# A change to a kernel

A Trainium2 kernel in raw Bass. Each change is traced through the code before it is run; then its result is given, and at the end why.

## The inputs

From the reference program:

~~~python
D_MODEL = 1024
BATCH = 1
SEQ = 1024
DEPTH = 1
DEC_BATCH = 1
DEC_SEQ = 32
PAST_LEN = 128
CHUNK = 64
HEAD_DIM = 64
D_CONV = D_MODEL // 2
CONV_W = 3
SWA_HEADS = 8
SWA_KV = 2
WINDOW = 128
DSA_HEADS = 8
DSA_KV = 2
TOPK_MAX = 256
IDX_HEADS = 4
IDX_DIM = 64
QBLK = 128
D_FF = 2816
FFN_CONV_W = 3
EPS = 1e-6
NEG = -1e30
SCALE = HEAD_DIM ** -0.5
IDX_SCALE = IDX_DIM ** -0.5
SPLIT_SIZES = [D_CONV, D_CONV, D_CONV,
               SWA_HEADS * HEAD_DIM, SWA_KV * HEAD_DIM, SWA_KV * HEAD_DIM,
               DSA_HEADS * HEAD_DIM, DSA_KV * HEAD_DIM, DSA_KV * HEAD_DIM,
               IDX_HEADS * IDX_DIM, IDX_DIM, IDX_HEADS,
               D_MODEL, D_MODEL, D_MODEL]
SPLIT_POINTS = [int(v) for v in np.cumsum(SPLIT_SIZES)[:-1]]
P_IN = int(sum(SPLIT_SIZES))
kernel_name = 'hybrid_streaming_encoder_step'
_drawn_inputs = setup_inputs
def setup_inputs(seed: int = 0) -> dict:
    key = jax.random.key(seed)
    ks = jax.random.split(key, 24)
    def nrm(k, shape, scale):
        return jax.random.normal(k, shape, jnp.float32) * scale
    swa_cache = min(WINDOW, PAST_LEN)
    return {
        'x_prompt': nrm(ks[0], (BATCH, SEQ, D_MODEL), 1.0),
        'x_sample': nrm(ks[1], (DEC_BATCH, DEC_SEQ, D_MODEL), 1.0),
        'state_conv_a': nrm(ks[2], (DEPTH, DEC_BATCH, CONV_W - 1, D_CONV), 0.5),
        'cache_swa_k': nrm(ks[3], (DEPTH, DEC_BATCH, swa_cache, SWA_KV, HEAD_DIM), 1.0),
        'cache_swa_v': nrm(ks[4], (DEPTH, DEC_BATCH, swa_cache, SWA_KV, HEAD_DIM), 1.0),
        'cache_dsa_k': nrm(ks[5], (DEPTH, DEC_BATCH, PAST_LEN, DSA_KV, HEAD_DIM), 1.0),
        'cache_dsa_v': nrm(ks[6], (DEPTH, DEC_BATCH, PAST_LEN, DSA_KV, HEAD_DIM), 1.0),
        'cache_idx_k': nrm(ks[7], (DEPTH, DEC_BATCH, PAST_LEN, IDX_DIM), 1.0),
        'state_ffn_conv': nrm(ks[8], (DEPTH, DEC_BATCH, FFN_CONV_W - 1, D_FF), 1.0),
        'norm_mix': 1.0 + nrm(ks[9], (DEPTH, D_MODEL), 0.1),
        'w_in': nrm(ks[10], (DEPTH, D_MODEL, P_IN), D_MODEL ** -0.5),
        'conv_a': nrm(ks[11], (DEPTH, CONV_W, D_CONV), 0.5),
        'w_a_out': nrm(ks[12], (DEPTH, D_CONV, D_MODEL), D_CONV ** -0.5),
        'attn_sinks': nrm(ks[13], (DEPTH, SWA_HEADS), 0.5),
        'w_swa_o': nrm(ks[14], (DEPTH, SWA_HEADS * HEAD_DIM, D_MODEL), (SWA_HEADS * HEAD_DIM) ** -0.5),
        'w_dsa_o': nrm(ks[15], (DEPTH, DSA_HEADS * HEAD_DIM, D_MODEL), (DSA_HEADS * HEAD_DIM) ** -0.5),
        'w_out': nrm(ks[16], (DEPTH, D_MODEL, D_MODEL), D_MODEL ** -0.5),
        'norm_ffn': 1.0 + nrm(ks[17], (DEPTH, D_MODEL), 0.1),
        'w_gate': nrm(ks[18], (DEPTH, D_MODEL, D_FF), D_MODEL ** -0.5),
        'w_up': nrm(ks[19], (DEPTH, D_MODEL, D_FF), D_MODEL ** -0.5),
        'conv_ffn': nrm(ks[20], (DEPTH, FFN_CONV_W, D_FF), 0.5),
        'w_down': nrm(ks[21], (DEPTH, D_FF, D_MODEL), D_FF ** -0.5),
        'norm_final': 1.0 + nrm(ks[22], (D_MODEL,), 0.1),
    }
def setup_inputs(seed=0):
    import zlib
    import numpy as np
    out = dict(_drawn_inputs(seed))
    spreads = {}
    factors = {'attn_sinks': 45.146}
    for name, (base, spread) in spreads.items():
        noise = np.random.default_rng([zlib.crc32(name.encode()), seed]).standard_normal(out[name].shape)
        drawn = base * np.exp(spread * noise) if base else spread * noise
        out[name] = __import__('jax').numpy.asarray(drawn.astype(out[name].dtype))
    for name, factor in factors.items():
        out[name] = (out[name] * factor).astype(out[name].dtype)
    return out
~~~

## The kernel

This version passes the check below. Parts that the changes do not touch are left out, as marked.

~~~python
from contextlib import ExitStack, contextmanager
import concourse.bass as bass
from concourse import mybir
ALU = mybir.AluOpType
# ... lines 5 to 10 stand in the diff
SEQ, DEC = 1024, 32
TOK = SEQ + DEC
BANK = 512
NB = 3
PIECE = TOK // NB
NT = SEQ // P
D_CONV = 512
CT = D_CONV // P
HD = 64
NH, NKV = 8, 2
NJ = NH // NKV
# ... lines 22 to 29 left out
NEG = -1e30
TAKEN = -3.0e38
SCALE = HD ** -0.5
C_AB, C_AC, C_AX = 0, 512, 1024
# ... lines 34 to 36 left out
C_G = 3396
J_IDX = 0
J_A = J_IDX + 4
J_GA = J_A + 3 * CT
J_B = J_GA + KT + 2
# ... lines 42 to 49 stand in the diff
for _g in FFN_GROUPS:
    J_FFN.append(_n)
# ... lines 52 to 54 left out
V_NORM, V_CA, V_CF = 0, KT, KT + 3 * CT
V_NF = V_CF + 3 * FT
# ... lines 57 to 59 left out
N_CA, N_CF = 0, 4 * CT
N_COLS = N_CF + 4 * FT
# ... lines 62 to 71 stand in the diff
UNITS = KT // 2
STEPS_W = 1 + NT * NKV * 2
EARLY_UNITS = (UNITS, UNITS - 1)
def units_before(y):
    rest = len(LATE_GATES) * NB * UNITS - sum(EARLY_UNITS)
    return sum(EARLY_UNITS) + rest * max(y, 0) // STEPS_W
def pieces_of(y):
    first = 0 if y == 0 else units_before(y) // UNITS
    return range(first, units_before(y + 1) // UNITS)
def evicted(n):
    return n // 2 + n % 2
def apart(eng):
    eng.nop(nofuse=True)
class Steps:
    def __init__(self, eng, sem):
        self.eng, self.sem, self.n, self.marked = eng, sem, 0, 0
    def mark(self, instruction):
        instruction.then_inc(self.sem, 1)
        self.n, self.marked = self.n + 1, self.marked + 1
        return instruction
    def wait(self, mark=None):
        back = 0 if mark is None else self.marked - mark
        self.eng.wait_ge(self.sem, self.n if back == 0 else self.n - back)
# ... lines 95 to 101 left out
def build(nc, ins, outs):
    with ExitStack() as ctx:
        def sem(name):
            return ctx.enter_context(nc.semaphore(name))
        base = (nc.sbuf_base + 63) // 64 * 64
        UNIT = 4 * TOK
        def place(name, shape, dt, units, extra=0):
            return nc.alloc_sbuf_tensor_at(name, shape, dt, offset=base + int(units * UNIT) + extra)
        H_HI = place("h_hi", [P, KT, TOK], F32R, 0)
        X2 = place("residual", [P, KT, TOK], F32, 0)
        H_LO = place("h_lo", [P, KT, TOK], F32R, 8)
        G_HI = place("h2_hi", [P, KT, TOK], F32R, 8)
        XG = place("y_columns", [P, KT, TOK], F32, 8)
        MACC = place("merge_sum", [P, KT, TOK], F32, 16)
        M_HI = place("merged_hi", [P, KT, TOK], F32R, 16)
# ... lines 117 to 133 left out
        Q_LO = place("q_lo", [P, NJ, TOK], F32R, 30)
        O_HI = place("attn_hi", [P, NJ, TOK], F32R, 24)
# ... lines 136 to 141 stand in the diff
        F_LO = place("ffn_lo", [P, KT, TOK], F32R, 34)
        V_IN = place("vector_rows", [P, P], F32, 34)
        S_IN = place("state_rows", [P, P], F32, 34, 512)
        T0 = place("t0", [P, TOK + 4], F32, 42)
        T1 = place("t1", [P, TOK + 4], F32, 42, 4256)
        U = place("conv_in", [P, TOK + 4], F32, 42, 2 * 4256)
        T3 = place("t3", [P, TOK + 4], F32, 42, 3 * 4256)
# ... lines 149 to 156 left out
        PT_S = place("probs_t_sample", [P, 2, BANK], F32, 38, 8192)
# ... lines 158 to 160 left out
        LATE = place("late_gates", [P, 2, NB, PIECE], F32, 38, 16384 + 2048)
# ... lines 162 to 167 left out
        RAW = place("w_raw", [P, 2, KT, P], F32, 0, wbase)
        WHI = place("w_hi", [P, 2, KT, P], F32R, 0, wbase + 8192)
        WLO = place("w_lo", [P, 2, KT, P], F32R, 0, wbase + 16384)
        top = wbase + 24576
        fixed = {}
        def keep(name, cols, rows=P):
# ... lines 174 to 182 left out
        MASKW = keep("mask_window", 2 * P)
        MASK_S = keep("mask_sample", PAST + DEC)
# ... lines 185 to 198 left out
        PS = ctx.enter_context(nc.psum_tensor("ps", [P, 8, BANK], F32))
        raw_full = [sem("raw_full0"), sem("raw_full1")]
        hi_ready, lo_ready = sem("hi_ready"), sem("lo_ready")
        job_done = sem("job_done")
        taken = [sem("taken0"), sem("taken1")]
# ... lines 204 to 208 left out
        rows_t, rows_out = sem("rows_t"), sem("rows_out")
        side_in = [sem("side_in_idx"), sem("side_in_b"), sem("side_in_c")]
        stored = [sem("stored_idx"), sem("stored_b"), sem("stored_c")]
# ... lines 212 to 215 left out
        sum_ready, m_hi, m_lo = sem("sum_ready"), sem("m_hi"), sem("m_lo")
        q_hi = sem("q_hi")
        s_done, masked, negated, exp_done = sem("s_done"), sem("masked"), sem("negated"), sem("exp_done")
# ... lines 219 to 224 stand in the diff
        xr_in = [sem(f"xr_in{k}") for k in range(NT // 2 + 1)]
# ... lines 226 to 238 left out
        w_in = ins["w_in"][0].rearrange("(k p) n -> p k n", p=P)
        w_a = ins["w_a_out"][0].rearrange("(k p) n -> p k n", p=P)
        w_b = ins["w_swa_o"][0].rearrange("(g j d) n -> g d j n", g=NKV, d=HD)
        w_c = ins["w_dsa_o"][0].rearrange("(g j d) n -> g d j n", g=NKV, d=HD)
# ... lines 243 to 248 left out
        def x_rows(i):
# ... lines 250 to 255 stand in the diff
            return PS[0:rows, NB * k:NB * k + NB, 0:PIECE]
        def tokens(ap):
            return ap.rearrange("p (b n) -> p b n", b=NB)
        def tile_at(buf, j):
            return buf[:, bass.ds(j, 1), :].rearrange("p a (b n) -> p (a b) n", b=NB)
        def pairs(kind, first):
            x, q, o = first
            out = []
            for i in [NT] + list(range(NT)):
                sample = i == NT
                window = kind == "window"
                for g in range(1 if sample else NKV):
                    for half in range(1 if sample else 2):
# ... lines 269 to 272 left out
                        else:
# ... lines 274 to 276 left out
                            if window and i > 0:
                                mask = MASKW[:, :]
# ... lines 279 to 285 stand in the diff
                        chunks = [list(range(a, min(a + size, blocks))) for a in range(0, blocks, size)]
                        out.append(dict(x=x, i=i, g=g, half=half, sample=sample, window=window, n=n,
# ... lines 288 to 293 left out
        WINDOW, _next = pairs("window", (0, 0, 0))
        SPARSE, _next = pairs("sparse", _next)
# ... lines 296 to 305 left out
        def front(ps, y):
            found = [p for z, p in enumerate(ps) if z - p["ahead"] == y]
            return found[0] if found else None
# ... lines 309 to 311 left out
        def scores_of(pair, h):
# ... lines 313 to 322 stand in the diff
        X_BATCHES = [(0, 2), (2, 4), (4, 6), (6, NT + 1)]
# ... lines 324 to 336 left out
        def _(sp):
# ... lines 338 to 353 left out
            def free(n0, i, k):
                sp.wait_ge(lo_ready, n0 + 2 * i + k - 2)
                apart(sp)
            def load(k, dst_src):
                for dst, src in dst_src:
                    sp.dma_start(dst, src).then_inc(raw_full[k], 16)
            def plain(k, src, tiles=KT):
                half = tiles // 2
                return [(RAW[:, k, 0:half, :], src[:, 0:half]), (RAW[:, k, half:tiles, :], src[:, half:tiles])]
# ... lines 363 to 371 left out
            def gate_loads(n0, gate, split):
                with sp.Fori(0, KT) as j:
                    free(n0, j, 0)
                    load(0, plain(0, w_in[:, :, bass.ds(j * P + (C_G + gate * D), P)]))
                    free(n0, j, 1)
                    load(1, split(j))
            def head_rows(w):
                return lambda j: [(RAW[HD * g:HD * (g + 1), 1, 0:NJ, :], w[g, :, :, bass.ds(j * P, P)])
                                  for g in range(NKV)]
# ... lines 381 to 400 left out
            with sp.Fori(0, len(LATE_GATES) // 2) as i:
                for k in range(2):
                    free(J_WG, i, k)
# ... lines 404 to 410 stand in the diff
            load(1, plain(1, columns(w_o, P)))
            sp.wait_ge(job_done, J_WO - 1)
# ... lines 413 to 438 left out
        def _(pool):
            step = Steps(pool, pool_step)
            def load(dst, src, s):
                pool.dma_start(dst, src).then_inc(s, 16)
# ... lines 443 to 456 left out
            def split(n0, i, k):
                pool.wait_ge(hi_ready, n0 + 2 * i + k)
                nc.gpsimd.tensor_tensor(WLO[:, k, :, :], RAW[:, k, :, :], WHI[:, k, :, :].bitcast(F32),
                                        ALU.subtract).then_inc(lo_ready, 1)
            def gates(n0):
                with pool.Fori(0, KT) as j:
                    split(n0, j, 1)
                    split(n0, j + 1, 0)
# ... lines 465 to 487 left out
            def normalise(pair):
                pool.wait_ge(inverse, 2 * pair["x"] + 2)
                p = probs_of(pair, 0)
                inv = stat[:, pair["ub"], 5, 0:1].broadcast_to([P, pair["n"]])
                nc.gpsimd.tensor_tensor(p, p, inv, ALU.mult).then_inc(probs[0], 1)
# ... lines 493 to 523 left out
            pool.wait_ge(job_done, J_GB + 1)
# ... lines 525 to 538 stand in the diff
            pool.wait_ge(rb_ready, 3)
            at = 0
# ... lines 541 to 549 left out
            for at, width, o_p, o_s in ((N_CA, CT, 2, 9), (N_CF, FT, 8, 15)):
                for s, o in ((0, o_p), (1, o_s)):
                    a = at + 2 * s * width
                    pool.dma_start(tile_rows(outs[o][0, 0]), rows[a:a + 2 * width, :]).then_inc(states_out, 16)
            pool.wait_ge(stored[0], 32)
            pool.wait_ge(stored[1], 16 * 6)
            pool.wait_ge(stored[2], 16 * 4)
# ... lines 557 to 580 stand in the diff
                last = nc.tensor.transpose(out, in_, IDENT[p0:p0 + r, p0:p0 + r])
# ... lines 582 to 644 left out
            def gates(n0, hi, lo, ready, count):
                with pe.Fori(0, KT) as j:
                    project(n0, j, 0, H_HI, H_LO)
                    pe.wait_ge(ready, count)
                    project(n0, j, 1, hi, lo, tiles=CT)
# ... lines 650 to 654 left out
            def late_gates():
                for q in range(len(LATE_GATES) * NB):
# ... lines 657 to 661 left out
                    for t in range(KT):
# ... lines 663 to 666 left out
                        if t == KT - 1:
# ... lines 668 to 677 stand in the diff
                    n = rows_of(i)
                    transpose(PS[0:n, 6 + r % 2, (i - a) * P:(i - a + 1) * P],
                              src[:, i * P:i * P + n], rows_t if i == b - 1 else None)
            def attention_jobs(n0, side, r_c, k_tiles):
# ... lines 682 to 697 left out
                project(n0, 2, 1, H_HI, H_LO)
# ... lines 699 to 706 stand in the diff
                    pe.wait_ge(masked, 2 * max(x - 2, 0) + 2)
                elif not pair["window"]:
                    pe.wait_ge(masked, 2 * (x - 1) + h + 1)
                if pair["sample"]:
                    pe.wait_ge(staged, 5 if pair["window"] else 7)
                    rows = slice(HD * h, HD * (h + 1))
# ... lines 713 to 737 left out
            def pv(pair, c):
                q, g = pair["q"] + c, pair["g"]
# ... lines 740 to 746 stand in the diff
                for at, b in enumerate(pair["chunks"][c]):
# ... lines 748 to 774 stand in the diff
                    pt(pair, 0)
                    fill(units - units // 2)
                    if y > 0:
                        pv(ps[y - 1], len(ps[y - 1]["chunks"]) - 1)
# ... lines 779 to 784 stand in the diff
                last = ps[-1]
# ... lines 786 to 797 stand in the diff
                    pe.wait_ge(xr_out, i)
                    r = rows_of(i)
                    for j in range(KT):
# ... lines 801 to 807 stand in the diff
                    project(J_WO, i, k, M_HI, M_LO)
# ... lines 809 to 855 left out
        def _(act):
            def copy(out, in_):
                return nc.scalar.activation(out, in_, ACT.Copy)
            def split(n0, i, k):
                act.wait_ge(raw_full[k], 32 * (n0 // 2 + i + k))
                if not (isinstance(i, int) and n0 + 2 * i + k <= 2):
                    act.wait_ge(job_done, n0 + 2 * i + k - 2)
                copy(WHI[:, k, :, :], RAW[:, k, :, :]).then_inc(hi_ready, 1)
            def following(n0, i, k):
                split(n0, i, 1) if k == 0 else split(n0, i + 1, 0)
            def done(n0, i, k):
                act.wait_ge(job_done, n0 + 2 * i + k)
# ... lines 868 to 955 left out
            def late_gate(q):
# ... lines 957 to 961 left out
                if q == 0:
                    act.wait_ge(stored[1], 16 * 6)
                if p == 0 and w >= 2:
                    act.wait_ge(taken[w % 2], evicted(J_WG + w - 2))
# ... lines 966 to 982 stand in the diff
                if n0 == J_B:
                    act.wait_ge(stored[0], 32)
                copy(tokens(K_T[:, :]), group(0))
                copy(tokens(K_HI[:, :]), group(0)).then_inc(q_hi, 1)
# ... lines 987 to 1017 left out
            def exp(pair, h):
                x, ub = pair["x"], pair["ub"]
                act.wait_ge(negated, 2 * x + (2 if pair["window"] else h + 1))
                p = probs_of(pair, h)
                nc.scalar.activation(p, p, ACT.Exp, bias=stat[:, ub, 1, h:h + 1],
                                     accum_out=stat[:, ub, 2, h:h + 1]).then_inc(exp_done, 1)
                if h == 1 and pair["window"]:
                    act.wait_ge(sink_shift, x + 1)
                    nc.scalar.activation(stat[:, ub, 4, :], stat[:, ub, 3, :], ACT.Exp).then_inc(sink_exp, 1)
            def normalise(pair, h):
                act.wait_ge(inverse, 2 * pair["x"] + h + 1)
                p = probs_of(pair, h)
                nc.scalar.activation(p, p, ACT.Copy, scale=stat[:, pair["ub"], 5, h:h + 1]).then_inc(probs[h], 1)
            def pt_high(pair, c):
# ... lines 1032 to 1038 left out
                else:
                    n = 2 * P * len(pair["chunks"][c])
                    copy(PT_HI[:, q % 2, 0:n], PS[:, 4 + q % 2, 0:n]).then_inc(pt_hi, 1)
            def output(pair):
                act.wait_ge(pv_done, pair["q"] + len(pair["chunks"]))
                for g in groups_of(pair):
# ... lines 1045 to 1051 stand in the diff
                normalise(ps[0], 1)
# ... lines 1053 to 1083 stand in the diff
                act.wait_ge(xr_t, i + 1)
                src = PS[:, 6:8, :].rearrange("p b (j t) -> p (b j) t", t=P)
                copy(X2[:, :, i * P:i * P + r], src[:, :, 0:r]).then_inc(xr_out, 1)
# ... lines 1087 to 1154 left out
        def _(dve):
            step = Steps(dve, vector_step)
            V_ = nc.vector
            def split(n0, i, k):
                dve.wait_ge(hi_ready, n0 + 2 * i + k)
                V_.tensor_tensor(WLO[:, k, :, :], RAW[:, k, :, :], WHI[:, k, :, :].bitcast(F32),
                                 ALU.subtract).then_inc(lo_ready, 1)
            def following(n0, i, k):
                split(n0, i, 1) if k == 0 else split(n0, i + 1, 0)
            def done(n0, i, k):
                dve.wait_ge(job_done, n0 + 2 * i + k)
# ... lines 1166 to 1247 left out
            def score(i):
                return MASK[:, SEL_AT[i]:SEL_AT[i] + (i + 1) * P] if i < NT else MASK_S[:, :]
# ... lines 1250 to 1266 left out
            def select(*work):
                after = {}
                for r in range(max(rounds for _, rounds in work)):
                    for find in (True, False):
                        for slot, (i, rounds) in enumerate(work):
# ... lines 1272 to 1276 left out
                            else:
                                step.wait()
                            apart(dve)
                            step.mark(V_.max(top, s) if find else V_.match_replace(s, top, s, TAKEN))
# ... lines 1281 to 1288 stand in the diff
                                 PS[:, NB * k:NB * k + 2, 0:PIECE],
# ... lines 1290 to 1313 left out
            for m in range(3 * CT):
# ... lines 1315 to 1328 left out
                V_.tensor_tensor(T1[:, SEQ:TOK], T3[:, SEQ + 2:TOK + 2], T0[:, SEQ:TOK],
                                 ALU.mult).then_inc(a_sum, 1)
# ... lines 1331 to 1337 stand in the diff
                            select(*before)
                        if later:
# ... lines 1340 to 1359 stand in the diff
                    dve.wait_ge(q_hi, heads + n + 1)
                    V_.tensor_tensor(out, group(k), high.bitcast(F32), ALU.subtract).then_inc(taken[k], 1)
# ... lines 1362 to 1398 left out
                    V_.tensor_tensor_reduce(out=out, in0=scores_of(pair, h), in1=pair["mask"], scale=SCALE,
                                            scalar=-3.4e38, op0=ALU.add, op1=ALU.max,
                                            accum_out=top).then_inc(masked, 1)
# ... lines 1402 to 1448 left out
            def output(pair):
                dve.wait_ge(o_hi, pair["o"] + 1)
                for g in groups_of(pair):
                    src, high, out = attn_sums(pair, g)
                    last = V_.tensor_tensor(out, src, high.bitcast(F32), ALU.subtract)
                last.then_inc(o_lo, 1)
            def attend(ps):
# ... lines 1456 to 1467 left out
                for y, pair in enumerate(ps):
# ... lines 1469 to 1472 left out
                    else:
# ... lines 1474 to 1477 left out
                        if ahead:
                            mask_max(ahead, 0)
                            mask_max(ahead, 1)
# ... lines 1481 to 1489 stand in the diff
                output(ps[-1])
# ... lines 1491 to 1500 left out
            V_.scalar_tensor_tensor(tile_at(MACC, 1), tokens(T0[:, 0:TOK]), 1.0, tile_at(MACC, 1), ALU.add,
                                    ALU.mult).then_inc(taken[1], 1)
# ... lines 1503 to 1519 stand in the diff
            following(J_WO, 0, 1)
# ... lines 1521 to 1620 left out
def kernel(**inputs):
# ... lines 1622 to 1627 left out
    for name in _INS:
        a = _np.ascontiguousarray(inputs[name])
        arrays[f"in_{name}"] = a
        ins[name] = nc.dram_tensor(f"in_{name}", a.shape, _mybir.dt.from_np(a.dtype), kind="ExternalInput").ap()
# ... lines 1632 to 1636 left out
~~~

## The check

Each version is built for the chip and then run in the instruction-level simulator with its race detector on. The run must end, and the outputs must be finite and agree with the reference within bounds. A version can fail by a data race, a semaphore race, a deadlock, NaN or inf, wrong values, a read of memory that it has not written, or a refusal by the build. The simulator fills memory that was never written with NaN and refuses most reads of bytes that still belong to an earlier tile.

## Change 1, to the kernel above

~~~diff
--- before.py
+++ after.py
@@ -5,6 +5,7 @@
 ACT = mybir.ActivationFunctionType
 F32 = mybir.dt.float32
 F32R = mybir.dt.float32r
+BF16 = mybir.dt.bfloat16
 P = 128
 D = 1024
 KT = D // P
@@ -42,8 +43,9 @@
 J_WG = J_B + NJ + 2
 J_GB = J_WG + KT - 2
 J_C = J_GB + 2 * KT
-J_GC = J_C + NJ + 2
-J_WO = J_GC + 2 * KT
+J_SG = J_C + NJ + 2
+J_BC = J_SG + NB * KT
+J_WO = J_BC + KT
 J_FFN = []
 J_DOWN = []
 _n = J_WO + KT
@@ -62,10 +64,43 @@
 SEL = [i for i in range(NT) if (i + 1) * P > TOPK]
 SEL_AT = {}
 _at = 0
-for _i in SEL:
+for _i in (7, 5, 6, 2, 3, 4):
     SEL_AT[_i] = _at
     _at += (_i + 1) * P
 SEL_COLS = _at
+assert sorted(SEL_AT) == SEL
+ROUNDS = ((0, 256), (256, 768), (768, TOK))
+SPARSE_ORDER = (0, 1, 4, 5, 6, 7, 3, 2)
+MM_US = 0.461e-3
+def sparse_slots():
+    places = [(-1, 0)]
+    weights = [KT * 3 * ROUNDS[0][1] * MM_US]
+    steps = [2] + [max((i + 2) // 2, 1) for i in range(NT) for _ in range(NKV * 2)]
+    total = sum(3 * KT * KT * (b - a) * MM_US for a, b in ROUNDS) - weights[0]
+    for y, count in enumerate(steps):
+        for c in range(count + 1):
+            places.append((y, c))
+            weights.append(total / len(steps) / (count + 1))
+    costs = [(3 * (b - a) * MM_US, q) for r, (a, b) in enumerate(ROUNDS)
+             for q in range(KT * r, KT * r + KT) for t in range(KT)]
+    out, at, spent, due = {}, 0, 0.0, 0.0
+    for place, weight in zip(places, weights):
+        due += weight
+        tiles, ended = 0, None
+        while at < len(costs) and ended is None and spent + costs[at][0] / 2 <= due:
+            spent += costs[at][0]
+            tiles += 1
+            at += 1
+            if at % KT == 0:
+                ended = costs[at - 1][1]
+        out[place] = (tiles, ended)
+    last = places[-1]
+    assert len(costs) - at <= KT, (len(costs), at)
+    if at < len(costs):
+        assert out[last][1] is None
+        out[last] = (out[last][0] + len(costs) - at, costs[-1][1])
+    return out
+SPARSE_SLOTS = sparse_slots()
 def rows_of(i):
     return P if i < NT else DEC
 LATE_GATES = list(range(2, KT))
@@ -136,6 +171,10 @@
         O_LO = place("attn_lo", [P, NJ, TOK], F32R, 30)
         G_LO = place("h2_lo", [P, KT, TOK], F32R, 24)
         MASK = place("key_mask", [P, SEL_COLS], F32, 34)
+        MASK16 = place("key_mask_16", [P, SEL_COLS], BF16, 34)
+        MASK_T = place("key_mask_copy", [P, D], BF16, 38, 14336)
+        GATE0 = place("gates_round0", [P, KT, ROUNDS[0][1]], F32, 34, 2 * SEL_COLS)
+        GATES = place("gates_in_h", [P, 2 * KT, TOK], F32, 0)
         S_SB = place("idx_scores", [P, 2, D], F32, 38, 4608)
         KI_ROWS = place("idx_k_rows", [P, NT + 1, HD], F32, 38, 4608 + 8192)
         M_LO = place("merged_lo", [P, KT, TOK], F32R, 34)
@@ -219,6 +258,7 @@
         sink_shift, sink_exp, inverse = sem("sink_shift"), sem("sink_exp"), sem("inverse")
         probs = [sem("probs_ready0"), sem("probs_ready1")]
         piece_done, gate_out, merged = sem("piece_done"), sem("gate_out"), sem("merged")
+        masks_out = sem("masks_out")
         pt_done, pt_hi, pt_lo, pv_done = sem("pt_done"), sem("pt_hi"), sem("pt_lo"), sem("pv_done")
         v_hi, v_lo = sem("v_hi"), sem("v_lo")
         o_hi, o_lo = sem("o_hi"), sem("o_lo")
@@ -250,6 +290,15 @@
             return ins["x_prompt"][0, i * P:(i + 1) * P, :] if i < NT else ins["x_sample"][0]
         def piece_at(buf, j, p):
             return buf[:, j, p * PIECE:(p + 1) * PIECE]
+        def sparse_gate(r, j):
+            a, b = ROUNDS[r]
+            if r == 0:
+                return GATE0[:, j, :], lambda bank: bank
+            if r == 1:
+                return GATES[:, 2 * j:2 * j + 2, 0:256], lambda bank: bank.rearrange("p (h n) -> p h n", h=2)
+            return GATES[:, j, 256:256 + b - a], lambda bank: bank
+        def merge_at(m):
+            return (T3 if m % 2 == 0 else U)[:, 0:TOK]
         def piece_bank(q):
             return PS[:, 1 + 2 * (q % 2), 0:PIECE]
         def group(k, rows=P):
@@ -279,7 +328,7 @@
                             elif n <= TOPK:
                                 mask = MASK0[:, 2 * P - n:2 * P]
                             else:
-                                mask = MASK[:, SEL_AT[i]:SEL_AT[i] + n]
+                                mask = MASK16[:, SEL_AT[i]:SEL_AT[i] + n]
                             head = g * NJ + 2 * half
                             sinks, negative = SINK[:, head:head + 2], NEG_SINK[:, head:head + 2]
                         size = 1 if sample else 2
@@ -313,10 +362,12 @@
             if pair["window"] and not pair["sample"]:
                 return PS[:, 2 * (pair["x"] % 2), h * 2 * P:h * 2 * P + pair["n"]]
             return PS[:, 2 * h:2 * h + 2, :].rearrange("p b n -> p (b n)")[:, 0:pair["n"]]
+        def sums_bank(pair, g):
+            return 6 + g if pair["window"] else 3 if pair["sample"] and g == 1 else 7
         def attn_sums(pair, g):
             rows, n = slice(HD * g, HD * (g + 1)), DEC if pair["sample"] else P
             at = pair["i"] * P
-            return (PS[rows, 6 + g, 0:NJ * n].rearrange("p (j t) -> p j t", j=NJ),
+            return (PS[rows, sums_bank(pair, g), 0:NJ * n].rearrange("p (j t) -> p j t", j=NJ),
                     O_HI[rows, :, at:at + n], O_LO[rows, :, at:at + n])
         def groups_of(pair):
             return range(NKV) if pair["sample"] else [pair["g"]]
@@ -404,7 +455,16 @@
                     load(k, plain(k, w_in[:, :, bass.ds(i * (2 * P) + (C_G + (LATE_GATES[0] + k) * P), P)]))
             gate_loads(J_GB, 1, head_rows(w_b))
             attention_loads(J_C, C_QC, (C_KC, C_VC))
-            gate_loads(J_GC, 2, head_rows(w_c))
+            for r in range(NB):
+                with sp.Fori(0, KT // 2) as i:
+                    for k in range(2):
+                        free(J_SG + KT * r, i, k)
+                        load(k, plain(k, w_in[:, :, bass.ds(i * (2 * P) + (C_G + 2 * D + k * P), P)]))
+            for m, j in enumerate(SPARSE_ORDER):
+                n = J_BC + m
+                free(0, n // 2, n % 2)
+                load(n % 2, [(RAW[HD * g:HD * (g + 1), n % 2, 0:NJ, :], w_c[g, :, :, j * P:(j + 1) * P])
+                             for g in range(NKV)])
             free(J_WO, 0, 0)
             load(0, plain(0, columns(w_o, 0)))
             free(J_WO, 0, 1)
@@ -525,14 +585,15 @@
             pool.wait_ge(stored[1], 16 * 6)
             load(KC[:, :], kv(ins["cache_dsa_k"][0, 0]), side_in[2])
             load(VC[:, :], kv(ins["cache_dsa_v"][0, 0]), side_in[2])
-            for n in range(J_C + 1, J_GC + 1):
+            for n in range(J_C + 1, J_SG + 1):
                 split(0, n // 2, n % 2)
             pool.wait_ge(rows_out, R_C_V + 3)
             for new, o_p, o_s in ((K_ROWS, 5, 12), (V_ROWS, 6, 13)):
                 out = kv(outs[o_p][0, 0]).rearrange("(t p) d -> p t d", p=P)
                 pool.dma_start(out, new[:, 0:NT, :]).then_inc(stored[2], 16)
                 pool.dma_start(kv(outs[o_s][0, 0]), new[0:DEC, NT, :]).then_inc(stored[2], 16)
-            gates(J_GC)
+            for n in range(J_SG + 1, J_WO + 1):
+                split(0, n // 2, n % 2)
             pool.wait_ge(ss_var, 1)
             nc.gpsimd.tensor_tensor(ss[0:96, 2, 0:11], ss[0:96, 1, 0:11],
                                     ss[0:96, 3, 0:1].broadcast_to([96, 11]), ALU.pow).then_inc(ss_pow, 1)
@@ -557,24 +618,23 @@
             pool.wait_ge(states_out, 16 * 4)
         @block.tensor
         def _(pe):
-            def project(n0, i, k, hi, lo, tiles=KT, rows=P, ready=None, between=None):
+            def project(n0, i, k, hi, lo, tiles=KT, rows=P, ready=None, between=None, order=None, pieces=None):
                 pe.wait_ge(lo_ready, n0 + 2 * i + k)
                 if not (isinstance(i, int) and n0 + 2 * i + k <= 2):
                     pe.wait_ge(taken[k], n0 // 2 + i + k - 1)
-                for t in range(tiles):
+                for m, t in enumerate(order or range(tiles)):
                     if ready:
-                        pe.wait_ge(ready[0], ready[1] + t + 1)
+                        pe.wait_ge(ready[0], ready[1] + m + 1)
                     for w, x in ((WHI, hi), (WHI, lo), (WLO, hi)):
-                        for b in range(NB):
+                        for b, (a, e) in enumerate(pieces or [(b * PIECE, (b + 1) * PIECE) for b in range(NB)]):
                             last = nc.tensor.matmul(
-                                PS[0:rows, NB * k + b, 0:PIECE], w[:, k, t, 0:rows],
-                                x[:, t, b * PIECE:(b + 1) * PIECE],
-                                start=t == 0 and w is WHI and x is hi,
-                                stop=t == tiles - 1 and w is WLO)
-                    if t == tiles - 1:
+                                PS[0:rows, NB * k + b, 0:e - a], w[:, k, t, 0:rows], x[:, t, a:e],
+                                start=m == 0 and w is WHI and x is hi,
+                                stop=m == tiles - 1 and w is WLO)
+                    if m == tiles - 1:
                         last.then_inc(job_done, 1)
-                    if between and t in between:
-                        between[t]()
+                    if between and m in between:
+                        between[m]()
             def transpose(out, in_, s=None):
                 r = in_.shape[0]
                 p0 = in_.start_partition()
@@ -668,10 +728,27 @@
                             last.then_inc(job_done if p == NB - 1 else piece_done, 1)
                         if t % 2 == 1:
                             yield
-            late = late_gates()
+            def sparse_gates():
+                for n in range(J_SG, J_BC):
+                    a, b = ROUNDS[(n - J_SG) // KT]
+                    pe.wait_ge(lo_ready, n)
+                    if n > J_SG:
+                        pe.wait_ge(taken[(n - 1) % 2], evicted(n - 1))
+                    for t in range(KT):
+                        for wt, x in ((WHI, H_HI), (WHI, H_LO), (WLO, H_HI)):
+                            last = nc.tensor.matmul(PS[:, 6, 0:b - a], wt[:, n % 2, t, :], x[:, t, a:b],
+                                                    start=t == 0 and wt is WHI and x is H_HI,
+                                                    stop=t == KT - 1 and wt is WLO)
+                        if t == KT - 1:
+                            last.then_inc(job_done, 1)
+                        yield
+            late, sparse = late_gates(), sparse_gates()
             def fill(units):
                 for _ in range(units):
                     next(late)
+            def fill_sparse(y, c):
+                for _ in range(SPARSE_SLOTS[y, c][0]):
+                    next(sparse)
             def row_group(r, src, a, b):
                 pe.wait_ge(rows_out, r - 1)
                 for i in range(a, b):
@@ -699,8 +776,10 @@
                 pe.wait_ge(taken[0], n0 // 2 + 2)
                 if side == 1:
                     fill(EARLY_UNITS[0])
+                pe.wait_ge(rows_out, r_v + 3)
+                if side == 2:
+                    fill_sparse(-1, 0)
                 pe.wait_ge(taken[1], n0 // 2 + 3)
-                pe.wait_ge(rows_out, r_v + 3)
             def qk(pair, h):
                 x, n = pair["x"], pair["n"]
                 if pair["window"] and h == 0 and x >= 1:
@@ -740,7 +819,7 @@
                 pe.wait_ge(pt_hi, q + 1)
                 pe.wait_ge(pt_lo, q + 1)
                 if c == 0 and pair["half"] == 0:
-                    before = pair["o"] - (1 if pair["sample"] or (pair["i"], g) == (0, 0) else 2)
+                    before = pair["o"] - (1 if pair["sample"] or (pair["i"], g) == (0, 0) or not pair["window"] else 2)
                     if before >= 0:
                         pe.wait_ge(o_lo, before + 1)
                 blocks = len(pair["chunks"]) * (1 if pair["sample"] else 2)
@@ -748,27 +827,26 @@
                     if pair["sample"]:
                         v, rows = (VC[:, :], P) if b == 0 else (VS[0:DEC, :], DEC)
                         for h in range(NKV):
-                            last = nc.tensor.matmul(PS[:, 6 + h, 0:P], v, PT_S[0:rows, q % 2, h * P:(h + 1) * P],
+                            last = nc.tensor.matmul(PS[:, sums_bank(pair, h), 0:P], v, PT_S[0:rows, q % 2, h * P:(h + 1) * P],
                                                     start=b == 0, stop=b == 1)
                         continue
                     key = pair["first"] + b
                     end = b == pair["chunks"][-1][-1]
                     for v, p in ((V_HI, PT_HI), (V_HI, PT_LO), (V_LO, PT_HI)):
-                        last = nc.tensor.matmul(PS[:, 6 + g, 2 * P * pair["half"]:2 * P * (pair["half"] + 1)],
+                        last = nc.tensor.matmul(PS[:, sums_bank(pair, g),
+                                                   2 * P * pair["half"]:2 * P * (pair["half"] + 1)],
                                                 v[:, key, :], p[:, q % 2, 2 * P * at:2 * P * (at + 1)],
                                                 start=b == 0 and v is V_HI and p is PT_HI,
                                                 stop=end and v is V_LO)
                 last.then_inc(pv_done, 1)
-            def attend(ps):
+            def attend_window(ps):
                 for pair in ps[0:2]:
                     qk(pair, 0)
                     qk(pair, 1)
-                if ps is WINDOW:
-                    fill(EARLY_UNITS[1])
+                fill(EARLY_UNITS[1])
                 for y, pair in enumerate(ps):
-                    units = units_before(y + 1) - units_before(y) if ps is WINDOW else 0
-                    late = y + 2 < len(ps) and ps[y + 2]["ahead"] == 1
-                    if y + 2 < len(ps) and not late:
+                    units = units_before(y + 1) - units_before(y)
+                    if y + 2 < len(ps):
                         qk(ps[y + 2], 0)
                         qk(ps[y + 2], 1)
                     fill(units // 2)
@@ -779,6 +857,26 @@
                     for c in range(1, len(pair["chunks"])):
                         pt(pair, c)
                         pv(pair, c - 1)
+                last = ps[-1]
+                pv(last, len(last["chunks"]) - 1)
+                pe.wait_ge(masked, 2 * (last["x"] + 1))
+            def attend_sparse(ps):
+                for pair in ps[0:2]:
+                    qk(pair, 0)
+                    qk(pair, 1)
+                for y, pair in enumerate(ps):
+                    late = y + 2 < len(ps) and ps[y + 2]["ahead"] == 1
+                    if y + 2 < len(ps) and not late:
+                        qk(ps[y + 2], 0)
+                        qk(ps[y + 2], 1)
+                    fill_sparse(y, 0)
+                    for c in range(len(pair["chunks"])):
+                        pt(pair, c)
+                        fill_sparse(y, c + 1)
+                        if c > 0:
+                            pv(pair, c - 1)
+                        elif y > 0:
+                            pv(ps[y - 1], len(ps[y - 1]["chunks"]) - 1)
                     if late:
                         qk(ps[y + 2], 0)
                         qk(ps[y + 2], 1)
@@ -786,12 +884,14 @@
                 pv(last, len(last["chunks"]) - 1)
                 pe.wait_ge(masked, 2 * (last["x"] + 1))
             attention_jobs(J_B, 1, R_B_C, K_LAST)
-            attend(WINDOW)
+            attend_window(WINDOW)
             pe.wait_ge(gate_out, 1 + len(LATE_GATES) * NB)
             gates(J_GB, O_HI, O_LO, o_lo, WINDOW[-1]["o"] + 1)
             attention_jobs(J_C, 2, R_C_C, TRIPLES)
-            attend(SPARSE)
-            gates(J_GC, O_HI, O_LO, o_lo, SPARSE[-1]["o"] + 1)
+            attend_sparse(SPARSE)
+            pe.wait_ge(o_lo, SPARSE[-1]["o"] + 1)
+            for n in range(J_BC, J_WO):
+                project(0, n // 2, n % 2, O_HI, O_LO, tiles=CT, pieces=ROUNDS)
             def x_tile(i):
                 def run():
                     pe.wait_ge(xr_in[i // 2], 16)
@@ -801,7 +901,7 @@
                         transpose(PS[:, 6 + j // 4, (j % 4) * P:(j % 4) * P + r],
                                   XR[0:r, i, j * P:(j + 1) * P], xr_t if j == KT - 1 else None)
                 return run
-            project(J_WO, 0, 0, M_HI, M_LO, ready=(m_lo, 0), between={t: x_tile(t - 5) for t in (5, 6, 7)})
+            project(J_WO, 0, 0, M_HI, M_LO, ready=(m_lo, 0), order=SPARSE_ORDER, between={t: x_tile(t - 5) for t in (5, 6, 7)})
             project(J_WO, 0, 1, M_HI, M_LO, between={t: x_tile(t + 3) for t in range(6)})
             with pe.Fori(1, KT // 2) as i:
                 for k in range(2):
@@ -966,17 +1066,25 @@
                 nc.scalar.activation(LATE[:, w % 2, p, :], piece_bank(q), ACT.Tanh, scale=0.5).then_inc(gate_out, 1)
                 if p == NB - 1 and w < len(LATE_GATES) - 1:
                     split(J_WG, w // 2 + 1, w % 2)
-            def gates(n0, merged=False):
+            def sparse_gates(y, c):
+                ended = SPARSE_SLOTS[y, c][1]
+                if ended is None:
+                    return
+                n, j = J_SG + ended, ended % KT
+                out, fit = sparse_gate(ended // KT, j)
+                a, b = ROUNDS[ended // KT]
+                done(0, n // 2, n % 2)
+                if ended == 0:
+                    act.wait_ge(masks_out, len(SEL))
+                nc.scalar.activation(out, fit(PS[:, 6, 0:b - a]), ACT.Tanh, scale=0.5).then_inc(taken[n % 2], 1)
+                split(0, n // 2 + 1, n % 2)
+            def gates(n0):
                 with act.Fori(0, KT) as j:
                     following(n0, j, 0)
                     done(n0, j, 0)
                     act.wait_ge(taken[1], n0 // 2 + j)
                     nc.scalar.activation(tokens(T0[:, 0:TOK]), group(0), ACT.Tanh, scale=0.5).then_inc(taken[0], 1)
                     following(n0, j, 1)
-                    if merged:
-                        act.wait_ge(sum_ready, j + 1)
-                        apart(act)
-                        nc.scalar.mul(tile_at(M_HI, j), tokens(T3[:, 0:TOK]), 0.5).then_inc(m_hi, 1)
             def attention_jobs(n0, side, r_c, k_tiles):
                 following(n0, 0, 0)
                 done(n0, 0, 0)
@@ -1045,7 +1153,33 @@
                     src, high, _ = attn_sums(pair, g)
                     last = copy(high, src)
                 last.then_inc(o_hi, 1)
-            def attend(ps):
+            def attend_window(ps):
+                for pair in ps[0:2]:
+                    exp(pair, 0)
+                    exp(pair, 1)
+                normalise(ps[0], 1)
+                for y, pair in enumerate(ps):
+                    ahead = front(ps, y)
+                    after = ps[y + 1] if y + 1 < len(ps) else None
+                    pt_high(pair, 0)
+                    if after:
+                        normalise(after, 1)
+                    if ahead:
+                        exp(ahead, 0)
+                    for c in range(1, len(pair["chunks"])):
+                        pt_high(pair, c)
+                    if ahead:
+                        exp(ahead, 1)
+                    if y > 0 and ps[y - 1]["last"]:
+                        output(ps[y - 1])
+                    if y == 0:
+                        split(J_WG, 0, 1)
+                    for q in pieces_of(y):
+                        late_gate(q)
+                output(ps[-1])
+            def attend_sparse(ps):
+                split(J_SG, 0, 1)
+                sparse_gates(-1, 0)
                 for pair in ps[0:2]:
                     exp(pair, 0)
                     exp(pair, 1)
@@ -1053,31 +1187,39 @@
                 for y, pair in enumerate(ps):
                     ahead, count = front(ps, y), len(pair["chunks"])
                     after = ps[y + 1] if y + 1 < len(ps) else None
+                    sparse_gates(y, 0)
                     for c in range(max(count, 4)):
                         if c < count:
                             pt_high(pair, c)
+                            sparse_gates(y, c + 1)
                         if c == 0 and after and after["ahead"] == 2:
                             normalise(after, 1)
+                        if c == 0 and y > 0 and ps[y - 1]["last"]:
+                            output(ps[y - 1])
                         if c < 2 and ahead:
                             exp(ahead, c)
                         if c == 2 and after and after["ahead"] == 1:
                             normalise(after, 1)
-                    if y > 0 and ps[y - 1]["last"]:
-                        output(ps[y - 1])
-                    if ps is WINDOW:
-                        if y == 0:
-                            split(J_WG, 0, 1)
-                        for q in pieces_of(y):
-                            late_gate(q)
                 output(ps[-1])
             attention_jobs(J_B, 1, R_B_C, K_LAST)
-            attend(WINDOW)
-            act.wait_ge(stored[1], 16 * 6)
+            attend_window(WINDOW)
             gates(J_GB)
             attention_jobs(J_C, 2, R_C_C, TRIPLES)
-            attend(SPARSE)
+            attend_sparse(SPARSE)
             act.wait_ge(stored[2], 16 * 4)
-            gates(J_GC, merged=True)
+            def merged_high(m):
+                act.wait_ge(sum_ready, m + 1)
+                apart(act)
+                nc.scalar.mul(tile_at(M_HI, SPARSE_ORDER[m]), tokens(merge_at(m)), 0.5).then_inc(m_hi, 1)
+            for m in range(KT):
+                n = J_BC + m
+                if m > 0:
+                    merged_high(m - 1)
+                if n + 2 <= J_WO:
+                    done(0, n // 2, n % 2)
+                    split(0, n // 2 + 1, n % 2)
+            merged_high(KT - 1)
+            act.wait_ge(taken[(J_WO - 1) % 2], evicted(J_WO - 1))
             following(J_WO, 0, 0)
             for i in range(NT + 1):
                 r = rows_of(i)
@@ -1281,8 +1423,18 @@
                             after[slot] = step.marked
                 step.wait()
             def to_mask(i):
-                step.mark(V_.tensor_scalar(score(i), score(i), TAKEN, NEG, ALU.not_equal, ALU.mult))
+                if i == NT:
+                    step.mark(V_.tensor_scalar(score(i), score(i), TAKEN, NEG, ALU.not_equal, ALU.mult))
+                    step.wait()
+                    return
+                mask = MASK16[:, SEL_AT[i]:SEL_AT[i] + (i + 1) * P]
+                if SEL_AT[i] > 0:
+                    V_.tensor_scalar(mask, score(i), TAKEN, NEG, ALU.not_equal, ALU.mult).then_inc(masks_out, 1)
+                    return
+                copy = MASK_T[:, 0:(i + 1) * P]
+                step.mark(V_.tensor_scalar(copy, score(i), TAKEN, NEG, ALU.not_equal, ALU.mult))
                 step.wait()
+                V_.tensor_copy(mask, copy).then_inc(masks_out, 1)
             def conv_input(k, other):
                 full = 2 * PIECE
                 V_.tensor_tensor(U[:, 2:2 + full].rearrange("p (b n) -> p b n", b=2),
@@ -1331,7 +1483,7 @@
                 dve.wait_ge(a_hi, t + 1)
                 V_.tensor_tensor(tile_at(A_LO, t), tokens(T1[:, 0:TOK]),
                                  tile_at(A_HI, t).bitcast(F32), ALU.subtract).then_inc(a_lo, 1)
-            def gates(n0, mode, before=(), later=()):
+            def gates(n0, before=(), later=()):
                 with dve.Fori(0, KT) as j:
                     with step.loop(j, KT, 2 * sum(rounds for _, rounds in (*before, *later))):
                         if before:
@@ -1340,20 +1492,36 @@
                             select(*later)
                         done(n0, j, 1)
                         dve.wait_ge(taken[0], n0 // 2 + j)
-                        gate = tokens(T0[:, 0:TOK])
-                        acc = tile_at(MACC, j)
-                        if mode == "middle":
-                            dve.wait_ge(merged, j + len(LATE_GATES) * (NB - 1))
-                        V_.scalar_tensor_tensor(tokens(T1[:, 0:TOK]), gate, 1.0, group(1), ALU.add,
+                        dve.wait_ge(merged, j + len(LATE_GATES) * (NB - 1))
+                        V_.scalar_tensor_tensor(tokens(T1[:, 0:TOK]), tokens(T0[:, 0:TOK]), 1.0, group(1), ALU.add,
                                                 ALU.mult).then_inc(taken[1], 1)
-                        if mode == "last":
-                            dve.wait_ge(taken[1], n0 // 2 + j + 1)
-                            V_.tensor_tensor(tokens(T3[:, 0:TOK]), acc, tokens(T1[:, 0:TOK]),
-                                             ALU.add).then_inc(sum_ready, 1)
-                            dve.wait_ge(m_hi, j + 1)
-                            V_.scalar_tensor_tensor(tile_at(M_LO, j), tokens(T3[:, 0:TOK]), 0.5,
-                                                    tile_at(M_HI, j).bitcast(F32), ALU.mult,
-                                                    ALU.subtract).then_inc(m_lo, 1)
+            def sparse_merge():
+                def low(m):
+                    dve.wait_ge(m_hi, m + 1)
+                    j = SPARSE_ORDER[m]
+                    V_.scalar_tensor_tensor(tile_at(M_LO, j), tokens(merge_at(m)), 0.5,
+                                            tile_at(M_HI, j).bitcast(F32), ALU.mult, ALU.subtract).then_inc(m_lo, 1)
+                for m, j in enumerate(SPARSE_ORDER):
+                    n = J_BC + m
+                    done(0, n // 2, n % 2)
+                    if m == 0:
+                        for k in range(2):
+                            dve.wait_ge(taken[k], evicted(J_BC - 2 + k))
+                    else:
+                        dve.wait_ge(sum_ready, m)
+                    for r, (a, b) in enumerate(ROUNDS):
+                        gate, fit = sparse_gate(r, j)
+                        last = V_.scalar_tensor_tensor(fit(T1[:, a:b]), gate, 1.0,
+                                                       fit(PS[:, NB * (n % 2) + r, 0:b - a]), ALU.add, ALU.mult)
+                    last.then_inc(taken[n % 2], 1)
+                    dve.wait_ge(taken[n % 2], evicted(n))
+                    if m >= 2:
+                        dve.wait_ge(m_lo, m - 1)
+                    V_.tensor_tensor(tokens(merge_at(m)), tile_at(MACC, j), tokens(T1[:, 0:TOK]),
+                                     ALU.add).then_inc(sum_ready, 1)
+                    if m > 0:
+                        low(m - 1)
+                low(KT - 1)
             def attention_jobs(n0, side, r_v, *work):
                 heads = (NJ + 1) * (side - 1)
                 def low(n, out, high):
@@ -1481,9 +1649,11 @@
                         for c in range(max(count, 4)):
                             if c < count:
                                 pt_low(pair, c)
+                            if c == 0 and y > 0 and ps[y - 1]["last"]:
+                                output(ps[y - 1])
                             if c <= 1 and after and not early:
                                 invert(after, c)
-                    if y > 0 and ps[y - 1]["last"]:
+                    if window and y > 0 and ps[y - 1]["last"]:
                         output(ps[y - 1])
                     if window and y < 32:
                         select((SEL[1], 1))
@@ -1503,17 +1673,18 @@
             attention_jobs(J_B, 1, R_B_V, ((NT, TOPK_S // 8), (SEL[3], 2)), ((SEL[5], 4),), ((SEL[5], 3), (SEL[3], 1)),
                            ((SEL[5], 4),), ((SEL[5], 4),))
             to_mask(NT)
+            to_mask(SEL[5])
             to_mask(SEL[3])
-            to_mask(SEL[5])
             attend(WINDOW)
             to_mask(SEL[1])
-            gates(J_GB, "middle", ((SEL[4], 2), (SEL[0], 2)), ((SEL[4], 2), (SEL[0], 2)))
+            gates(J_GB, ((SEL[4], 2), (SEL[0], 2)), ((SEL[4], 2), (SEL[0], 2)))
             to_mask(SEL[4])
             to_mask(SEL[0])
             attention_jobs(J_C, 2, R_C_V, *[((SEL[2], 6),)] * 3, ((SEL[2], 7),), ((SEL[2], 7),))
             attend(SPARSE)
-            gates(J_GC, "last")
+            sparse_merge()
             V_.memset(T0[:, 0:TOK], 0.0).then_inc(ssq_sum, 1)
+            dve.wait_ge(m_lo, KT)
             V_.memset(U[:, 0:2], 0.0)
             dve.wait_ge(lo_ready, J_WO)
             following(J_WO, 0, 0)
~~~

### Trace

1. Hunks in order.
   - Constants: `J_SG`=60, `J_BC`=84, `J_WO`=92 replace `J_GC`. `SEL_AT` is reordered and `SPARSE_SLOTS` built.
   - New views: `MASK16`, `MASK_T`, `GATE0`, `GATES`; new semaphore `masks_out`.
   - Sparse sums move to bank 7 (bank 3 for sample g=1); gates use bank 6.
   - SP and Pool: loads and splits for 24 gate jobs and 8 `w_c` jobs.
   - PE: `project` gains `order` and `pieces`; `sparse_gates`, `fill_sparse`; `attend` is split in two.
   - ACT: `sparse_gates`, two attends, `merged_high`; the tanh into `T0` for the third merge is removed.
   - DVE: bf16 `to_mask`, `sparse_merge`, the `output` move, `dve.wait_ge(m_lo, KT)`.

2. Does a bf16 mask overwrite live scores? `SEL_AT` is 7:0, 5:1024, 6:1792, 2:2688, 3:3072, 4:3584; `SEL_COLS`=4224. The F32 bytes are 7:0–4096, 5:4096–7168, 6:7168–10752, then on to 16896. The bf16 bytes are 7:0–2048, 5:2048–3584, 6:3584–5376, 2:5376–6144, 3:6144–7168, 4:7168–8448. Mask 7 overlaps itself and goes through `MASK_T` with `step.wait()`. Mask 5 lands in dead scores of 7; 3 and 2 land in scores of 5; 6 lands in 7 and 5; 4 lands in scores of 6. The conversion order 7, 5, 3, 6, 2 and then 4 suits this. The call for `SEL[2]` is left out.

3. `to_mask` lost its final `step.wait()`. Can a mask be read stale? ACT waits `masks_out` at 6 in slot (-1,0), before its first exp; DVE consumes ACT products from earlier pairs well before the mask read of i=2 (pair index 9). That chain orders the read.

4. `GATE0` covers 8448–16640 of the mask region, inside 16896, and its first write follows `act.wait_ge(masks_out, len(SEL))`. Slot (-1,0) has weight 8·3·256·MM_US, exactly eight tiles, so `ended`=0 falls there.

5. `GATES` over H. Round 1 writes columns 0–255, which only round 0 read. Round 2 writes 256–543 of units 0–7, which round 1 read. ACT waits for the job and PE completes in order, so H is dead where written.

6. `M_LO` over `GATE0`: tiles 0 and 1 end at 8448; 4 to 7 start at 16896. Tile 3 (12672–16896) covers gates 4 to 7, already read, and tile 2 comes last. `X2` over `GATES`: ACT reaches its residual copy after `merged_high(KT - 1)`, which needs `sum_ready` 8 and so the last gate read. XR's address is left out.

7. Job counts. ACT splits 61 in `attend_sparse`, then each gate n splits n+2, up to 85; the merge loop splits 86 to 92. Pool splits 61 to 92. SP adds 32 per job in both forms. `evicted(60)`=30 and `evicted(83)`=42 match `project`'s 41 and 42 for jobs 84 and 85. Does ACT's increment for 61 mix with DVE's for 59? PE waits `taken[1]` at 30 before any tile of 61. No mixing.

8. Banks. Scores use 0–3, transposes 4–5, sums 7, gates 6. Sample g=1 uses bank 3, while early scores have n≤512 and stay in banks 0 and 2. The `before` term now waits for the single previous output; ACT and DVE issue `output(ps[y - 1])` after chunk 0, before PE's next `pv` needs it. No cycle. Row transposes also used bank 6, but `rows_out` at `r_v + 3` now precedes `fill_sparse(-1, 0)`.

9. Slots: chunk counts 2 (the sample, size 1) and (i+2)//2 (size 2) agree with the chunking. PE and ACT visit (y,0) and (y,c+1) at matching points. The three pieces are 256, 512 and 288 columns, each within a bank.

10. `sparse_merge` buffers. Writes of T1 follow `taken` waits at m=0 and `sum_ready` waits after that, writes of T3/U follow `taken` and `m_lo` waits; reuse at m≥2 waits `m_lo` m-1. The U memset gained `m_lo` KT. Within compute engines this is ordered.

11. What went with the removed tanh? Earlier, ACT executed `act.wait_ge(stored[2], 16 * 4)`, then wrote T0 and incremented `taken[0]`, and DVE waited on that before writing T1. So T1 was ordered behind the stores of `K_ROWS` and `V_ROWS`. Now DVE at m=0 waits on `done(J_BC)` and on `taken` values that come from ACT's tanh in `attend_sparse`, before the `stored[2]` wait. The split of 84 also precedes it. So the first T1 and T3 writes, and U at m=1, have no printed order after those stores; only from m=2 on, through `m_hi`, is it inherited.

12. Do the rows overlap these buffers? `LATE` spans 38 units + 18432 to + 26880, that is offsets 1536–9984 from unit 42: T0's tail, all of T1 and the head of U. `late_gate` waits `stored[1]` before its first `LATE` write, and the old code waited again before T0, which points to rows lying there. Two row tiles of 9·128 floats take 9216 bytes. Their `place` lines are left out, so the overlap is inferred. The Trainium skill's DMA page says that completion is known only through the full semaphore count, so elapsed time supplies no order.

13. Ranking: counts, banks, masks and gate overlays close. The one open place is the T1/T3/U write against the `stored[2]` DMA reads. If the rows lie as the `LATE` wait suggests, an unordered write against a DMA read would be met, a data race. The forecast leans that way, with doubt because the addresses are unseen.

Verdict before the run: it fails with a data race (chance of passing: 50 in 100).

### Result

The version passed the check. It also gave the right result on a Trainium2 chip.

## Why change 1 passed

A near version failed with a data race:

~~~text
RaceCondition: Single-core race (core 0)
WRITE(conv_in_90) without proper synchronization with prior op READ(conv_in_90) which is DVE instruction #1329, but this WRITE is only synchronized with DVE instructions through #1327.
Prior Instruction I-14077 : DVE TensorScalarPtr wait:S[m_hi]>=8 out=[dt.float32r@merged_lo_84_set+2112:[[8448, 128], [1, 1056]]] in=[dt.float32@conv_in_90_set:[[1060, 128], [1, 1056]], 0.5, dt.float32@merged_hi_55_set+2112:[[8448, 128], [1, 1056]]] op0=AluOpType.mult reverse0=False op1=AluOpType.subtract reverse1=False apply_transpose=False is_tensor_scalar_addr=False is_scalar_tensor_tensor=True is_tensor_tensor_scan=False negate_second_output=False  update:S[m_lo]++1
[cut]
~~~

From that version to this one:

~~~diff
--- before.py
+++ after.py
@@ -1685,4 +1685,5 @@
             sparse_merge()
             V_.memset(T0[:, 0:TOK], 0.0).then_inc(ssq_sum, 1)
+            dve.wait_ge(m_lo, KT)
             V_.memset(U[:, 0:2], 0.0)
             dve.wait_ge(lo_ready, J_WO)
~~~

The most exposed place is the end of `sparse_merge()`. `merge_at` alternates `T3` and `U`, so the eighth merge (m=7) sums into `U`, and `low(KT - 1)` reads it while writing `merged_lo`. Two DVE instructions later, `V_.memset(U[:, 0:2], 0.0)` overwrites the first two columns of that read. The line `dve.wait_ge(m_lo, KT)` keeps it right: the eighth `m_lo` increment is the completion of that read.

The near version lacks only this line. The printed part of its message names the read: DVE instruction #1329, waiting `m_hi`>=8 with input `conv_in_90`, is `low(7)`; the write to `conv_in_90` that the repair orders behind it is the memset. Inside the loop the last own wait is `m_lo` 6 (m=7). The `m_hi` 8 wait reaches back through ACT's `sum_ready` 8 to the last add, likely #1327. That leaves `low(6)` and `low(7)` uncovered, matching "only synchronized with DVE instructions through #1327".

The deciding rule comes from the message: queue order on DVE does not count as ordering a write behind an earlier read. In the kernel before the change, the same memset was safe because the merge summed only into `T3` and did not read `U`.

Reuse inside the loop is covered by `dve.wait_ge(m_lo, m - 1)`. The chip gave the right result with the wait; the near version on a chip is not run.

The trace in hindsight. Step 10 reached the deciding line, but gave it one short sentence: "The U memset gained `m_lo` KT." It never asked which instruction still reads `U` there, nor counted that the loop's last wait reaches only `m_lo` 6.

The forecast in step 13 went wrong. Step 11 is fair in noting that the first `T1` and `T3` writes have no printed order behind `act.wait_ge(stored[2], 16 * 4)`. Step 12 then assumed that the key and value rows share bytes with them, because `late_gate` waits on `stored[1]` before `LATE`. That wait names no address, and `LATE` also covers the tail of `T0`, so by itself it does not prove that the rows lie in `T1`, `T3` or `U`. A missing printed order does not prove a race; the run passed, so the passing version shows no such fault.

Step 7 also has a slip: `evicted(60)`=30 does not match 41. The pair that matches `project`'s 41 and 42 is `evicted(82)`=41 and `evicted(83)`=42, so its conclusion stands.

The printed code also shows that everything from `merged_high(0)` on, including the `T0` memset, follows the `stored[2]` wait.

To carry over. When a merge loop starts to alternate between two scratch buffers, check that each later same-engine overwrite of either buffer waits on the completion of its last read. An ordering gap in the printed code between a write and a DMA's read is a race only if the two share bytes and no line left out orders them.
